# A change to a kernel

A Trainium2 kernel in Tile. Each change is traced through the code before it is run; then its result is given, and at the end why.

## The inputs

From the reference program:

~~~python
D_MODEL = 1024
BATCH = 1
SEQ = 512
DEPTH = 1
GRID_W = 64
N_HEADS = 8
HEAD_DIM = 64
ATTN_WIDTH = N_HEADS * HEAD_DIM
CONV_WIDTH = D_MODEL // 2
CONV_K = 3
WIN_ROWS_MAX = 8
WIN_COLS = 16
Q_COL_BLOCK = 16
KEY_COL_SPAN = 32
D_FF = 4 * D_MODEL
EPS = 1e-6
NEG_INF = -1e30
PROJ_SPLITS = [ATTN_WIDTH, ATTN_WIDTH, ATTN_WIDTH, CONV_WIDTH, CONV_WIDTH, CONV_WIDTH, D_MODEL]
PROJ_WIDTH = 3 * ATTN_WIDTH + 3 * CONV_WIDTH + 2 * D_MODEL
DEPTH_2 = 2
N_A_LAYERS = DEPTH_2 // 2
N_B_LAYERS = DEPTH_2 - N_A_LAYERS
D_FF_2 = 2816
RMS_EPS = 1e-6
RWKV_HEAD = 64
RWKV_HEADS = D_MODEL // RWKV_HEAD
DECAY_LORA = 64
AAA_LORA = 64
GATE_LORA = 128
GN_EPS = 64e-5
ATT_HEAD = 64
Q_HEADS = D_MODEL // ATT_HEAD
KV_HEADS = 4
GROUP = Q_HEADS // KV_HEADS
WINDOW = 128
BLOCK = 128
KV_WIDTH = KV_HEADS * ATT_HEAD
MASK_VALUE = -1e30
_drawn_inputs = setup_inputs
def setup_inputs(seed=0):
    out = dict(first_inputs(seed))
    for name, value in second_inputs(seed + 1).items():
        if name != "x":
            out[name + "_2"] = value
    return out
def setup_inputs(seed=0):
    import zlib
    import numpy as np
    out = dict(_drawn_inputs(seed))
    spreads = {}
    factors = {'q_norm_g': 8.0,
     'k_norm_g': 8.0,
     'rwkv_w1_2': 8.0,
     'rwkv_w2_2': 8.0,
     'rwkv_gn_b_2': 3.492,
     'attn_b_q_2': 8.0}
    for name, (base, spread) in spreads.items():
        noise = np.random.default_rng([zlib.crc32(name.encode()), seed]).standard_normal(out[name].shape)
        drawn = base * np.exp(spread * noise) if base else spread * noise
        out[name] = __import__('jax').numpy.asarray(drawn.astype(out[name].dtype))
    for name, factor in factors.items():
        out[name] = (out[name] * factor).astype(out[name].dtype)
    return out
~~~

## The kernel

This version passes the check below. Parts that the changes do not touch are left out, as marked.

~~~python
import bisect
import heapq
import math
from contextlib import ExitStack
import numpy as np
import concourse.bass as bass
import concourse.tile as tile
from concourse import mybir
from concourse._compat import with_exitstack
F32 = mybir.dt.float32
F32R = mybir.dt.float32r
I32 = mybir.dt.int32
AF = mybir.ActivationFunctionType
ALU = mybir.AluOpType
AX = mybir.AxisListType
PSUM = bass.MemoryType.PSUM
P = 128
T = 512
D = 1024
DC = D // P
NEG = -1e30
NA = 56
WARM = 6
BEFORE = 44
SLACKS = {"gn_task": 6.0, "prep": 2.5, "scan_task": 2.0}
GROUPS = ((0, 7), (7, 15), (15, 22))
BANKS = {"m": 4, "t": 4}
URGENT = {"task": 1000, "gn_task": 1000, "run": 1000}
_VEC = {}
def _vec_layout():
    col = 0
    for name, n in [
        ("norm1_g", 8), ("norm2_g", 8), ("norm_g", 96), ("conv_w", 12), ("qk_g", 2), ("mu", 48),
        ("a0", 8), ("k_a", 8), ("r_k", 8), ("gn_g", 8), ("gn_b", 8), ("kv_norm_g", 8),
        ("b_k", 2), ("b_q", 8), ("b_o", 8),
    ]:
        _VEC[name] = col
        col += n
    return col
NVEC = _vec_layout()
C_ID, C_ONES, C_BONES, C_UBLK, C_MA, C_SWA, C_SEL = 0, 128, 256, 384, 512, 640, 896
NCST = C_SEL + 1
R_KK, R_BV, R_SINK = 0, 1024, 1280
NROW = R_SINK + 16
class _Lane:
    def __init__(self):
        self.s, self.e = [], []
    def place(self, ready, dur):
        s, e = self.s, self.e
        i, t = bisect.bisect_right(e, ready), ready
        if i < len(s) and s[i] <= t:
            t, i = e[i], i + 1
        first, begin = i, t
        while i < len(s) and s[i] - t < dur:
            dur -= s[i] - t
            t, i = e[i], i + 1
        t += dur
        end = t
        if i > first or (first > 0 and e[first - 1] >= begin):
            if first > 0 and e[first - 1] >= begin:
                first -= 1
                begin = s[first]
            end = max(t, e[i - 1])
        s[first:i] = [begin]
        e[first:i] = [end]
        return t
class _Emit:
    SLACK = 1.1
    RINGS = {"wr": 3, "wh": 5, "wl": 5}
    def __init__(self):
        self.now, self.q, self.n, self.inside = 0.0, [], 0, False
        self.seq, self.begun = {}, set()
        self.last = self.hot = 0.0
        self.lanes = {k: _Lane() for k in ("act", "vt", "gp", "hw", "dma")}
        self.w, self.r, self.slot, self.ring, self.banks = {}, {}, {}, {}, {k: [] for k in BANKS}
        self.slots = None
        self.urgent = 0
        self.shape, self.pos = (128, 128), (0, 0)
    @staticmethod
    def keys(ap):
        name = ap.tensor.name
        width = ap.ap[0][0]
        if ap.space == bass.MemoryType.DRAM or width < 512:
            return [name]
        c0 = ap.offset % width
        c1 = c0 + sum((n - 1) * s for s, n in ap.ap[1:])
        return [(name, i) for i in range(c0 * 2 // width, c1 * 2 // width + 1)]
    def ready(self, aps):
        return max((self.w.get(k, 0.0) for ap in aps for k in self.keys(ap)), default=0.0)
    def avail(self, aps):
        return max((self.slot.get(ap.tensor.name, 0.0) if ap.space == PSUM else self.ready([ap]) for ap in aps), default=0.0)
    def new(self, ap, tag):
        name, t = ap.tensor.name, 0.0
        if tag in self.RINGS:
            ring = self.ring.setdefault(tag, [])
            if len(ring) >= self.RINGS[tag]:
                t = self.r.get(ring[-self.RINGS[tag]], 0.0)
            ring.append(name)
        elif tag in BANKS:
            banks = self.banks[tag]
            if len(banks) == BANKS[tag]:
                old = min(banks, key=lambda n: self.r.get(n, 1e9))
                t = self.r.get(old, 0.0)
                banks.remove(old)
            banks.append(name)
        elif tag == "a" and self.slots is not None and self.slots:
            t = heapq.heappop(self.slots)
        self.slot[name] = t
        for k in self.keys(ap):
            self.w[k] = t
    def free(self, tiles, n):
        if self.slots is not None:
            for t in [self.r.get(ap.tensor.name, 0.0) for ap in tiles] + [self.now] * n:
                heapq.heappush(self.slots, t)
    def gate(self, outs, t):
        return max([t] + [self.seq.get(ap.tensor.tag, 0.0) for ap in outs if self.is_new(ap)])
    @staticmethod
    def is_dram(ap):
        return ap.space == bass.MemoryType.DRAM
    def is_new(self, ap):
        return not self.is_dram(ap) and ap.tensor.name not in self.begun
    def begin(self, outs, t):
        for ap in outs:
            if self.is_new(ap):
                self.begun.add(ap.tensor.name)
                self.seq[ap.tensor.tag] = max(self.seq.get(ap.tensor.tag, 0.0), t)
    def done(self, outs, aps, t, lat):
        for ap in aps:
            n = ap.tensor.name
            self.r[n] = max(self.r.get(n, 0.0), t)
        for ap in outs:
            for k in self.keys(ap):
                self.w[k] = max(self.w.get(k, 0.0), t + lat) if self.is_dram(ap) else t + lat
    def op(self, eng, name, outs, ins):
        n = 1
        for d in (ins[0] if name == "tensor_reduce" else outs[0]).shape[1:]:
            n *= d
        small = sum(ap.shape[-1] == 1 for ap in ins[1:] if len(ap.shape) == 2)
        if eng == "act":
            dur = (0.05 if ins[0].space == PSUM else 0.094) + n / 1200.0 + 0.093 * small
        elif eng == "gp":
            dur = 0.14 + n * (0.0021 if name == "tensor_tensor" else 0.0002 if name == "memset" else 0.0035)
        else:
            fast = name == "memset" or (name in ("tensor_scalar", "tensor_copy") and ins[0].space != PSUM)
            dur = 0.07 + n / (1920.0 if fast else 960.0) + 0.06 * (small > 0)
        ready = self.gate(outs, self.ready(outs + ins))
        t = self.lanes[eng].place(ready, dur)
        if self.urgent:
            t = min(t, ready + dur + 0.2)
        self.begin(outs, t - dur)
        self.done(outs, outs + ins, t, 0.1)
    def dma(self, out, in_):
        n = 4
        for d in out.shape:
            n *= d
        t = self.lanes["hw"].place(self.gate([out], self.ready([in_] if self.is_dram(out) else [out, in_])), 0.46)
        self.begin([out], t - 0.46)
        t = self.lanes["dma"].place(t + 0.6, n / 340e3 + 0.05)
        self.done([out], [out, in_], t, 1.4)
    def tile_time(self, out, lhsT, dur):
        rows, cols = (ap.ap[0][1] for ap in (lhsT, out))
        shape = (64 if rows == 64 else 32 if rows <= 32 else 128, 64 if cols == 64 else 32 if cols <= 32 else 128)
        pos = (lhsT.offset // lhsT.ap[0][0], out.offset // out.ap[0][0])
        if shape != self.shape:
            dur += 0.09
        elif pos != self.pos:
            dur *= 0.5
        self.shape, self.pos = shape, pos
        return dur
    def pe(self, out, ins, dur):
        start = max(self.now, self.avail([out] + ins))
        if start > self.last + 2.0:
            self.hot = start
        if start < self.hot + 3.0:
            dur *= 2
        self.now = self.last = start + dur
        self.done([out], ins, self.now, 0.25)
    def spawn(self, gen):
        handle = {"done": False}
        self.n += 1
        heapq.heappush(self.q, (self.now, self.n, gen, handle))
        return handle
    def _one(self):
        due, _, gen, handle = heapq.heappop(self.q)
        self.now = max(self.now, due)
        self.urgent = URGENT.get(gen.__name__, 0)
        try:
            wait = next(gen)
        except StopIteration:
            handle["done"] = True
            return
        finally:
# ... lines 193 to 195 left out
        else:
            due = max(self.now, self.avail(wait) + (SLACKS.get(gen.__name__, self.SLACK) if isinstance(wait, tuple) else 0.0))
        self.n += 1
        heapq.heappush(self.q, (due, self.n, gen, handle))
    def need(self, *aps):
        if self.inside:
            return
        t = self.avail(aps)
        self.inside = True
        while self.q and self.q[0][0] <= max(t, self.now):
            self._one()
        self.inside = False
    def until(self, cond):
        assert not self.inside
        self.inside = True
        while not cond():
            self._one()
        self.inside = False
class _Engine:
    def __init__(self, em, tc, eng, name):
        self.em, self.tc, self.eng, self.name = em, tc, eng, name
    def __getattr__(self, op):
        fn = getattr(self.eng, op)
        def call(*args, **kw):
            named = [("out" if i == 0 else "in", v) for i, v in enumerate(args)] + list(kw.items())
            aps = [(k, v) for k, v in named if isinstance(v, bass.AP)]
            outs = [v for k, v in aps if k in ("out", "accum_out")]
            ins = [v for k, v in aps if k not in ("out", "accum_out")]
            if op == "dma_start":
                self.em.dma(outs[0], ins[0])
            else:
                self.em.op(self.name, op, outs, ins)
            if not self.em.urgent or op == "dma_start":
                return fn(*args, **kw)
            with self.tc.high_priority(offset=self.em.urgent):
# ... lines 231 to 233 left out
def tile_net(ctx: ExitStack, tc: tile.TileContext, a: dict, out: bass.AP, dbg=None, stop=None):
    nc = tc.nc
    dbg = dbg or {}
    cpool = ctx.enter_context(tc.tile_pool(name="cpool", bufs=1))
    apool = ctx.enter_context(tc.tile_pool(name="apool", bufs=NA))
    wpool = ctx.enter_context(tc.tile_pool(name="wpool", bufs=5))
    spool = ctx.enter_context(tc.tile_pool(name="spool", bufs=24))
    hpool = ctx.enter_context(tc.tile_pool(name="hpool", bufs=8))
    psum = ctx.enter_context(tc.tile_pool(name="psum", bufs=1, space=PSUM))
    dram = ctx.enter_context(tc.tile_pool(name="dram", bufs=1, space=bass.MemoryType.DRAM))
    uid = [0]
    def nm(s):
        uid[0] += 1
        return f"{s}{uid[0]}"
    live, peak = [0], [0]
    def A(dt=F32):
        live[0] += 1
        peak[0] = max(peak[0], live[0])
        t_ = apool.tile([P, T], dt, tag="a", name=nm("a"))
        em.new(t_, "a")
        return t_
    def free(*tiles, n=0):
        live[0] -= len(tiles) + n
        em.free(tiles, n)
    def room(n):
        return live[0] + n <= NA
    def S():
        return spool.tile([P, 64], F32, tag="s", name=nm("s"))
    def H():
        return HX()[:, 0:256]
    def HX():
        return hpool.tile([P, 260], F32, tag="h", name=nm("h"))
    def PS(side=None):
        tag = "t" if (em.inside if side is None else side) else "m"
        t_ = psum.tile([P, T], F32, tag=tag, name=nm(tag), bufs=BANKS[tag])
        em.new(t_, tag)
        return t_
    def dump(name, ap):
        if name in dbg:
            dma(out=dbg[name], in_=ap)
    em = _Emit()
    vt, gp, act = _Engine(em, tc, nc.vector, "vt"), _Engine(em, tc, nc.gpsimd, "gp"), _Engine(em, tc, nc.scalar, "act")
    dma = _Engine(em, tc, nc.sync, "sync").dma_start
    MUL, ADD, SUB, MAX = ALU.mult, ALU.add, ALU.subtract, ALU.max
    HALF = (slice(0, 256), slice(256, 512))
    FULL = slice(0, 512)
    cst = cpool.tile([P, NCST], F32, name="cst")
    vec = cpool.tile([P, NVEC], F32, name="vec")
    row = cpool.tile([P, NROW], F32, name="row")
    ident = cst[:, C_ID : C_ID + 128]
    ones = cst[:, C_ONES : C_ONES + 128]
    onecol = cst[:, C_ONES : C_ONES + 1]
    bones = cst[:, C_BONES : C_BONES + 128]
    ublk = cst[:, C_UBLK : C_UBLK + 128]
    mA = cst[:, C_MA : C_MA + 128]
    swam = cst[:, C_SWA : C_SWA + 256]
    def V(name, i=0):
        c = _VEC[name] + i
        return vec[:, c : c + 1]
    def mm(out_, lhsT, rhs, start=True, stop=True):
        nc.tensor.matmul(out_, lhsT=lhsT, rhs=rhs, start=start, stop=stop)
        n = 1
        for d in rhs.shape[1:]:
            n *= d
        m = lhsT.shape[-1]
        dur = 0.0025 + (max(n, 2 * m if m > 64 else m) if rhs.dtype == F32R else n * 4) / 2400.0
        em.pe(out_, [lhsT, rhs], em.tile_time(out_, lhsT, dur))
    def mm3(ps, sh, sl, mh, ml, start, stop):
        mm(ps, sh, mh, start, False)
        mm(ps, sh, ml, False, False)
        mm(ps, sl, mh, False, stop)
    def transpose(out_, in_):
        nc.tensor.transpose(out_, in_, ident[: in_.shape[0], : in_.shape[0]])
        em.pe(out_, [in_], em.tile_time(out_, in_, 0.11))
    def tt(eng, out_, in0, in1, op):
        eng.tensor_tensor(out=out_, in0=in0, in1=in1, op=op)
    def copy(out_, in_, scale=None):
        if scale is None:
            act.activation(out=out_, in_=in_, func=AF.Copy)
        else:
            act.activation(out=out_, in_=in_, func=AF.Copy, scale=scale)
    def wload(src, n, rows=P, eng=None):
        raw = wpool.tile([P, 1024], F32, tag="wr", name=nm("wr"), bufs=3)
        hi = wpool.tile([P, 1024], F32R, tag="wh", name=nm("wh"))
        lo = wpool.tile([P, 1024], F32R, tag="wl", name=nm("wl"))
        for t_, tag in ((raw, "wr"), (hi, "wh"), (lo, "wl")):
            em.new(t_, tag)
        dma(out=raw[:rows, :n], in_=src)
        copy(hi[:rows, :n], raw[:rows, :n])
        tt(eng or vt, lo[:rows, :n], raw[:rows, :n], hi[:rows, :n].bitcast(F32), SUB)
        return hi, lo
    def split_into(pair, src, cols=FULL, scale=None, eng=None):
        hi, lo = pair[0][:, cols], pair[1][:, cols]
        copy(hi, src, scale)
        if scale is None:
            tt(eng or vt, lo, src, hi.bitcast(F32), SUB)
        else:
            vt.scalar_tensor_tensor(out=lo, in0=src, scalar=scale, in1=hi.bitcast(F32), op0=MUL, op1=SUB)
    def pair():
        return A(F32R), A(F32R)
    def split(src, scale=None, eng=None):
        pr = pair()
        split_into(pr, src, FULL, scale, eng)
        return pr
    def gemm(ps, w, n, ks, xs, cols=FULL, first=None, last=None, eng=None):
        first, last = ks[0] if first is None else first, ks[1] - 1 if last is None else last
        hi, lo = wload(w[n, :, ks[0] * 128 : ks[1] * 128], (ks[1] - ks[0]) * 128, eng=eng)
        for k in range(*ks):
            sl = slice((k - ks[0]) * 128, (k - ks[0] + 1) * 128)
            em.need(ps[:, cols], hi[:, sl], lo[:, sl], xs[k][0][:, cols], xs[k][1][:, cols])
            mm3(ps[:, cols], hi[:, sl], lo[:, sl], xs[k][0][:, cols], xs[k][1][:, cols], k == first, k == last)
    def gemm_head(w, ns, xs, ready):
        pss = [PS() for _ in ns]
        ws = [wload(w[n], 1024) for n in ns]
        for hf in range(2):
            em.until(lambda: ready(hf))
            cols = HALF[hf]
            for k in range(DC):
                sl = slice(k * 128, (k + 1) * 128)
                for ps, (hi, lo) in zip(pss, ws):
                    em.need(ps[:, cols], hi[:, sl], lo[:, sl], xs[k][0][:, cols], xs[k][1][:, cols])
                    mm3(ps[:, cols], hi[:, sl], lo[:, sl], xs[k][0][:, cols], xs[k][1][:, cols], k == 0, k == DC - 1)
        return pss
# ... lines 357 to 370 left out
    def rsqrt_(y, v, tmp):
        vt.tensor_scalar(out=y.bitcast(I32), in0=v.bitcast(I32), scalar1=1, scalar2=None, op0=ALU.logical_shift_right)
        vt.tensor_scalar(out=y.bitcast(I32), in0=y.bitcast(I32), scalar1=-1.0, scalar2=float(0x5F3759DF), op0=MUL, op1=ADD)
        for _ in range(3):
            vt.scalar_tensor_tensor(out=tmp, in0=y, scalar=-0.5, in1=y, op0=MUL, op1=MUL)
            tt(vt, tmp, tmp, v, MUL)
            vt.scalar_tensor_tensor(out=y, in0=tmp, scalar=1.5, in1=y, op0=ADD, op1=MUL)
    class Stat:
        def __init__(self, eps=1e-6, pre=None, post=None):
            self.acc, self.rb, self.s = A(), None, S()
            self.y = self.s[:, 0:4]
            self.first, self.ready = [True, True], [False, False]
            self.eps, self.pre, self.post = eps, pre, post
        def add(self, src, cols=FULL, eng=None):
            hs = [hf for hf in range(2) if cols in (FULL, HALF[hf])]
            if self.first[hs[0]]:
                act.activation(out=self.acc[:, cols], in_=src, func=AF.Square)
                for hf in hs:
                    self.first[hf] = False
            else:
                q = A()
                act.activation(out=q[:, cols], in_=src, func=AF.Square)
                tt(eng or gp, self.acc[:, cols], self.acc[:, cols], q[:, cols], ADD)
                free(q)
        def task(self, hf, bcast=True):
# ... lines 396 to 408 left out
            rsqrt_(y, v, t_)
            if self.pre is not None or self.post is not None:
                vt.scalar_tensor_tensor(out=y, in0=y, scalar=1.0 if self.post is None else self.post,
                                        in1=ones[:, 0:2] if self.pre is None else self.pre[:, b], op0=MUL, op1=MUL)
# ... lines 413 to 422 left out
            self.ready[hf] = True
        def all(self):
            return self.ready[0] and self.ready[1]
    def when(cond, fn):
        def g():
            while not cond():
                yield 0.25
            fn()
        return em.spawn(g())
    def attention(units, depth):
        state = {"next": 0, "busy": 0}
        def run(u):
            yield from u()
            state["busy"] -= 1
        while state["next"] < len(units) or state["busy"]:
            while state["busy"] < depth and state["next"] < len(units):
                em.spawn(run(units[state["next"]]))
                state["next"] += 1
                state["busy"] += 1
            yield 0.1
# ... lines 443 to 449 left out
    for c in range(DC):
        x.append(A())
        dma(out=x[c], in_=a["x"][:, c * T : (c + 1) * T])
        if c == 0:
# ... lines 454 to 458 left out
        if c == 0:
            xs.append(split(x[0], V("norm1_g", 0)))
    dma(out=cst, in_=a["cst"])
    xs += [split(x[c], V("norm1_g", c)) for c in range(1, DC)]
# ... lines 463 to 468 left out
    def squared():
        t_ = S()
        tt(vt, t_[:, 0:4], y1, y1, MUL)
        y1s.append(t_)
    when(st.all, squared)
    def qk_part(part, pss):
        raw, ss = [], S()
        for j in range(4):
# ... lines 477 to 479 left out
            vt.tensor_copy(r, pss[j])
            raw.append(r)
            vt.tensor_reduce(out=ss[:, 8 * j : 8 * j + 8], in_=sq.rearrange("p (h d) -> p h d", h=8), axis=AX.X, op=ADD)
        while not y1s:
            yield 0.25
        s2 = S()
# ... lines 486 to 495 left out
        for c in range(4):
# ... lines 497 to 501 left out
            copy(t_, ps, V("qk_g", part))
            qkT[part].append(t_)
    qkT = [[], []]
    hs = []
    for part in range(2):
        pss = [PS() for _ in range(4)]
        gemm_n(pss, a["w_qkv"][part], xs, first=wq if part == 0 else {})
        hs.append(em.spawn(qk_part(part, pss)))
    dma(out=row, in_=a["row"])
    pss = [PS() for _ in range(4)]
    gemm_n(pss, a["w_qkv"][2], xs)
    em.until(st.all)
    rb = st.rb
    vN = []
    for j in range(4):
        t_ = A()
        copy(t_, pss[j], y1[:, j : j + 1])
        vN.append(t_)
    vg = {0: vN[0], 2: vN[1], 4: vN[2], 6: vN[3]}
    for g in (1, 3, 5):
# ... lines 522 to 524 left out
        vg[g] = t_
    em.until(lambda: all(h_["done"] for h_ in hs))
    qT, kT = qkT
    G0 = (0, 1, 3, 4)
    VAR = (0, 1, 1, 2)
    ya = [None] * 4
    bias_t, po_t = {}, {}
    def na_unit(hp, j):
        HE = [(e, slice(64 * e, 64 * e + 64)) for e in range(2)]
        def unit():
            for hd in (2 * hp, 2 * hp + 1):
                if hd not in bias_t:
                    bias_t[hd] = bias_p.tile([P, 768], F32, tag="bias", name=nm("bias"))
# ... lines 538 to 549 left out
            for e in range(2):
                vt.reciprocal(out=st_[:, 4 + e : 5 + e], in_=st_[:, 2 + e : 3 + e])
                vt.tensor_scalar(out=s2[e], in0=s2[e], scalar1=st_[:, 4 + e : 5 + e], scalar2=None, op0=MUL)
            yield tuple(s2)
            pt = PS()
            for e in range(2):
# ... lines 556 to 574 left out
    with tc.tile_pool(name="bpool", bufs=4) as bias_p:
# ... lines 576 to 578 left out
        for i in range(4):
# ... lines 580 to 589 left out
            def tap(o, s, w):
                vt.scalar_tensor_tensor(out=cv[:, o[0] : o[1]], in0=z[:, s[0] : s[1]], scalar=w,
                                        in1=cv[:, o[0] : o[1]], op0=MUL, op1=ADD)
# ... lines 593 to 599 left out
            tt(gp, t_, t_, cv, MUL)
            yb.append(split(t_, eng=gp))
        em.until(lambda: att["done"])
    def rows_first(ap):
        return ap.rearrange("p (c r) -> p r c", r=8)
    def natural(ap):
        return ap.rearrange("p (r c) -> p r c", c=64)
    for n in range(DC):
        sg = []
        for m in range(2):
# ... lines 610 to 613 left out
            act.activation(out=t_, in_=t_, func=AF.Sigmoid)
            sg.append(t_)
        hi, lo = wload(a["w_br"][n], 1024)
        for m, ys in enumerate((ya, yb)):
# ... lines 618 to 624 left out
        mg.append(split(t_, eng=gp))
# ... lines 626 to 631 left out
        def __init__(self, gname=None, gidx=0):
            self.gname, self.gidx = gname, gidx
            self.xs = [pair() for _ in range(DC)] if gname else None
            self.st = Stat()
            self.n = [0, 0]
        def add(self, c, cols=FULL):
            if self.xs:
                split_into(self.xs[c], h[c][:, cols], cols, V(self.gname, self.gidx + c))
            self.st.add(h[c][:, cols], cols)
            for hf in range(2):
                if cols in (FULL, HALF[hf]):
                    self.n[hf] += 1
                    if self.n[hf] == DC:
                        em.spawn(self.st.task(hf))
        def full(self, hf):
            return self.n[hf] == DC
# ... lines 648 to 668 left out
        def mlp_hidden(j, ps):
            r = A()
            act.activation(out=r, in_=ps, func=AF.Relu)
            vt.scalar_tensor_tensor(out=r, in0=ps, scalar=0.0, in1=r, op0=MAX, op1=MUL)
            hid[j] = split(r, eng=gp)
# ... lines 674 to 689 left out
        def mlp_out(n, ps, cols):
            t_ = A()
            tt(vt, t_[:, cols], ps[:, cols], r2[:, cols], MUL)
            tt(vt, h[n][:, cols], t_[:, cols], h[n][:, cols], ADD)
            if gi == 3:
                en2.add(n, cols)
# ... lines 696 to 715 left out
    def post_norm(hf, o, so, gidx, on_h):
        yield from so.task(hf)
        cols = HALF[hf]
        for c in range(DC):
            oc = o[c] if o[c].shape[1] == 256 else o[c][:, cols]
            tt(gp if c % 4 == 3 else vt, oc, oc, so.rb[:, cols], MUL)
            vt.scalar_tensor_tensor(out=h[c][:, cols], in0=oc, scalar=V("norm_g", gidx + c),
                                    in1=h[c][:, cols], op0=MUL, op1=ADD)
            on_h(c, cols)
            if c % 2:
                yield 0.0
    class Finish:
        def __init__(self, h, en):
            self.h, self.en = h, en
            self.o, self.h_t = {}, {}
            em.spawn(self.turn())
        def turn(self):
            for j in range(4):
                while not self.en.full(j // 2):
                    yield 0.25
                for c in range(2):
                    ps, hs = PS(), self.h[4 * c : 4 * c + 4]
                    yield (ps, *hs)
                    for i in range(4):
                        transpose(ps[:, i * 128 : (i + 1) * 128], hs[i][:, j * 128 : (j + 1) * 128])
                    self.h_t[j, c] = A()
                    copy(self.h_t[j, c], ps)
        def group(self, lo_, hi_, hid, halves):
            def x_of(k, j):
                if lo_ == 0:
                    xh, xl, b = *hid[k], j
                else:
                    xh, xl, b = *halves[j // 2][k], j % 2
                return xh[:, b * 128 : (b + 1) * 128], xl[:, b * 128 : (b + 1) * 128]
# ... lines 750 to 764 left out
            def step(k, j):
                (xh, xl), (hi, lo) = x_of(k, j), ws[k]
                em.need(pss[j], xh, xl, hi, lo)
                mm3(pss[j], xh, xl, hi, lo, k == ks[0], k == ks[1] - 1)
            def load(k):
                n = min(2, ks[1] - k)
                hi, lo = wload(a["w_out_t"][c][:, k * 512 : (k + n) * 512], n * 512)
                for i in range(n):
                    ws[k + i] = hi[:, i * 512 : (i + 1) * 512], lo[:, i * 512 : (i + 1) * 512]
# ... lines 774 to 815 left out
    def ffn(layer, i, en, on_h=None, on_last=None):
# ... lines 817 to 825 left out
        for lo_, hi_ in GROUPS:
            hid, waits = {}, []
            def hidden(j, pg, pu):
# ... lines 829 to 834 left out
                def fn():
                    s_ = A()
                    tt(vt, s_, pg, st.rb, MUL)
                    act.activation(out=s_, in_=s_, func=AF.Silu)
                    tt(vt, s_, pu, s_, MUL)
                    if lo_ == 0:
                        split_into(hid[j], s_, eng=gp)
                    else:
                        for hf in range(2):
                            split_into(halves[hf][j], s_[:, HALF[hf]], slice(0, 256), eng=gp)
                if st.all():
                    fn()
                else:
                    waits.append(when(st.all, fn))
            js = list(range(lo_, hi_))
            if lo_ == 0:
# ... lines 851 to 854 left out
            for j in js:
                if j >= 3:
                    em.until(lambda: all(w_["done"] for w_ in waits))
                pg, pu = PS(), PS()
                gemm(pg, w_in, j, (0, 8), en.xs)
# ... lines 860 to 886 left out
    def spill(dst, t_):
        dma(out=dst, in_=t_)
    en_kv, en_f = None, None
    def on_h3(c, cols):
        nonlocal en_kv
        if en_kv is None:
            en_kv = Entry("kv_norm_g")
        en_kv.add(c, cols)
    hsp = dram.tile([DC, P, T], F32, name="hsp")
    lgd, kd_, kkd, vtd, bond = ({(q, j): dram.tile([P, T], F32, name=f"{n_}{q}{j}") for q in range(2) for j in range(4)}
                                for n_ in ("lg", "kt", "kkt", "vt", "bon"))
    rd, ad, gd = ([dram.tile([DC, P, 256], F32, name=f"{n_}{hf}") for hf in range(2)] for n_ in ("rd", "ad", "gd"))
    vd = [dram.tile([256, D], F32, name=f"vd{hf}") for hf in range(2)]
    def fetch(src):
        t_ = A()
        dma(out=t_, in_=src)
        return t_
    def fetch_q(d, q, j):
        t_ = A()
        dma(out=t_.rearrange("p (q t) -> p q t", q=4),
                          in_=d[j // 2][4 * q : 4 * q + 4, :, (j % 2) * 128 : (j % 2 + 1) * 128].rearrange("q p t -> p q t"))
        return t_
    def rwkv(on_h):
        nonlocal h
        live[0] = BEFORE
# ... lines 912 to 914 left out
        R_, W_, K_, V_, A_, G_ = range(6)
        LORA = {W_: ("w1", 64), A_: ("a1", 64), G_: ("g1", 128)}
        ORDER = [(0, K_), (0, W_), (0, A_), (0, R_), (0, V_), (0, G_), (1, K_), (1, W_), (1, A_), (1, R_), (1, V_), (1, G_)]
        LAST_A = [x for x in ORDER if x[0] == 0][-1]
        mixed = {x: [] for x in ORDER}
        made, used, flags = [0], [0], {}
        AHEAD = 8
        EARLY = 10
        MARGIN = [2]
        turn = [0]
        def alt():
            turn[0] += 1
            return gp if turn[0] % 2 else vt
# ... lines 928 to 941 left out
        def norm_task(hf):
            cols = HALF[hf]
            while not en_r.st.ready[hf]:
                yield 0.25
            yield [en_r.st.rb[:, cols],]
# ... lines 947 to 963 left out
        def mix_task():
            for hf, i in ORDER:
                for c in range(DC):
                    while made[0] >= used[0] + (AHEAD if (hf, i) in ORDER[:4] else 8) or (hf, c) not in ud or not room(MARGIN[0]):
                        yield 0.25
                    mixed[hf, i].append(mix_chunk(i, c, hf))
                    made[0] += i not in LORA or c % 2
                    if hf == 1 and i == ORDER[-1][1]:
                        free(ud[1, c])
                    if hf == 0 and (hf, i) == LAST_A:
                        free(ud[0, c])
                    yield mixed[hf, i][max(c - 2, 0)]
        for hf in range(2):
            em.spawn(norm_task(hf))
# ... lines 978 to 980 left out
        em.slots = [0.0] * (NA - live[0])
        def take(hf, i, k):
            em.until(lambda: len(mixed[hf, i]) > k)
            return mixed[hf, i][k]
        def token_major(w, i, hf):
# ... lines 986 to 1000 left out
        def lora1(w, m, hf, i):
            ps = PS()
            for k in range(DC):
                x_ = take(hf, i, k)[0]
                w_ = w[k * m // 512][:, k * m % 512 : k * m % 512 + m]
                em.need(ps[:m, HW], w_, x_)
                mm(ps[:m, HW], w_, x_, k == 0, k == DC - 1)
                if k % 2:
                    used[0] += 1
                    free(x_)
            mixed[hf, i] = None
            return ps
        def kkrow(wh):
            return row[:, R_KK + 512 * wh : R_KK + 512 * wh + 512]
        def keys_task(hf, pss):
            kraw, ss = [], S()
            for n, ((wh, jj), ps) in enumerate(pss.items()):
                t_, sq = A(), A()
                copy(t_, ps)
                kraw.append(t_)
                tt(vt, sq, ps, kkrow(wh), MUL)
                act.activation(out=sq, in_=sq, func=AF.Square)
# ... lines 1023 to 1070 left out
        def load_raw(src, n, rows=P):
            ts = [A() for _ in range(0, n, 512)]
            for i, t_ in enumerate(ts):
                dma(out=t_[:rows, :], in_=src[:, 512 * i : 512 * i + 512])
            return ts
        def lora2(hf, w, rows, mid, done_):
            ws = load_raw(a[w], 1024, rows)
            for n in range(DC):
                p2 = PS()
                w_ = ws[n // 4][0:rows, (n % 4) * 128 : (n % 4 + 1) * 128]
                yield (p2, w_, mid)
                mm(p2[:, HW], w_, mid[0:rows, :])
                done_(n, p2)
            free(*ws)
        def a_task(hf, ps):
            x_ = A()
            mid = x_[:, HW]
            copy(mid[0:64, :], ps[0:64, HW])
            def fin(n, p2):
                t_ = H()
                act.activation(out=t_, in_=p2[:, HW], func=AF.Sigmoid, bias=V("a0", n))
                spill(ad[hf][n], t_)
            yield from lora2(hf, "a2", 64, mid, fin)
            free(x_)
            flags["a", hf] = True
        def g_task(hf, ps):
            x_ = A()
            mid = x_[:, HW]
            act.activation(out=mid, in_=ps[:, HW], func=AF.Sigmoid)
            def fin(n, p2):
                t_ = H()
                copy(t_, p2[:, HW])
                spill(gd[hf][n], t_)
            yield from lora2(hf, "g2", 128, mid, fin)
            free(x_)
            flags["g", hf] = True
# ... lines 1107 to 1123 left out
        E, ARB, BKN, TT, PC, F = {}, {}, {}, {}, {}, {}
        done = {"prep": -1, "scan": [-1, -1], "z": [-1, -1]}
        fsc = [dram.tile([2, 32, 1024], F32, name=f"fsc{j}") for j in range(4)]
        xsc = [dram.tile([2, 8, 128, 64], F32, name=f"xsc{j}") for j in range(4)]
# ... lines 1128 to 1133 left out
        def prep(q, j):
# ... lines 1135 to 1153 left out
            def tv(t_, pr, c, x0=0, x1=64):
                return t_.rearrange("p (q c t) -> p q c t", q=4, c=2)[pr, :, c, x0:x1]
# ... lines 1156 to 1203 left out
                vt.scalar_tensor_tensor(out=rk[:, ps_], in0=r_[:, ps_], scalar=V("r_k", 4 * q + p), in1=k2[:, ps_], op0=MUL, op1=MUL)
            free(r_, k2)
            prepped[0] += 1
            if prepped[0] % 2 == 0:
                em.spawn(inverse(j))
            em.spawn(bonus(q, j, rk))
        def bonus(q, j, rk):
            while not flags.get(("v", j // 2, q)):
                yield 0.3
            vT = fetch(vtd[q, j])
            yield [vT, rk]
            pbn = PS()
            yield (pbn, rk)
            mm(pbn, bones, rk)
            tt(vt, vT, pbn, vT, MUL)
            spill(bond[q, j], vT)
            free(vT, rk)
        def inverse(j):
            at = ipool.tile([P, 1024], F32, tag="iat", name=nm("iat"))
            X = A()
            for w in range(2):
                dma(out=at[64 * w : 64 * w + 64, :], in_=fsc[j].rearrange("b u f -> (b u) f"))
            gp.memset(X, 0.0)
            for w in range(2):
                gp.memset(X[64 * w : 64 * w + 64, w:T:34], 1.0)
            yield [at, X]
            X4, A4 = X.rearrange("u (k i) -> u k i", i=32), at.rearrange("u (k i) -> u k i", k=32)
            for i in range(31):
                m, r = 31 - i, i // 2 + 1
                sh = [P, r, m]
                tmp = H()
                o = tmp[:, 0 : r * m].rearrange("u (k i) -> u k i", i=m)
                xo = X4[:, 0:r, i + 1 : 32]
                tt(gp, o, X4[:, 0:r, i : i + 1].broadcast_to(sh), A4[:, i : i + 1, i + 1 : 32].broadcast_to(sh), MUL)
                tt(gp, xo, xo, o, ADD)
                if i % 2:
                    yield [xo,]
            xd = xsc[j].rearrange("q u (e b k w) (c i) -> b w c (q u e) k i", e=2, b=2, w=2, c=2)
            for w in range(2):
                for b in range(2):
                    p0 = 64 * w + 32 * b
                    dma(out=xd[b, w, b], in_=X4[p0 : p0 + 32])
            free(X)
            tiles = []
            for q in range(2):
                t_ = A()
                dma(out=t_.rearrange("p (u i) -> p u i", u=8), in_=xsc[j][q].rearrange("u p i -> p u i"))
                tiles.append(t_)
            RA, RB = ([slice(64 * e + o_, 64 * e + o_ + 32) for e in range(2)] for o_ in (0, 32))
            UE = [(u, e, slice(u * 32, u * 32 + 32)) for u in range(8) for e in range(2)]
            for q in range(2):
                t_, f = tiles[q], F.pop((q, j))
                t8 = t_.rearrange("p (u i) -> p u i", u=8)
                pt = PS()
                yield (pt, t_)
                for u, e, cs in UE:
                    mm(pt[RA[e], cs], t8[RA[e], u, 0:32], ident[RA[e], RA[e]])
                t11 = H()
                for e in range(2):
                    copy(t11[RA[e], :], pt[RA[e], 0:256])
                pg = PS()
                yield (pg, t11)
                for u, e, cs in UE:
                    mm(pg[RB[e], cs], f[RA[e], u * 64 + 32 : u * 64 + 64], t11[RA[e], cs])
                g_ = H()
                for e in range(2):
                    copy(g_[RB[e], :], pg[RB[e], 0:256])
                pw = PS()
                yield (pw, g_)
                for u, e, cs in UE:
                    mm(pw[RA[e], cs], g_[RB[e], cs], t8[RB[e], u, 32:64])
                for e in range(2):
                    copy(t8[RA[e], :, 32:64], pw[RA[e], 0:256].rearrange("p (u i) -> p u i", u=8))
                TT[q, j] = t_
                free(f)
        prepped, scanned = [0], [0]
        def prep_task():
            for n in range(8):
                j, q = n // 2, n % 2
                hf = j // 2
                while not all(flags.get(n_) for n_ in (("k", hf, q), ("lg", hf), ("a", hf), ("r", hf, q))):
                    yield 0.3
                while n >= prepped[0] + 2 or not room(12):
                    yield 0.3
                em.spawn(prep(q, j))
                yield 0.3
        zq = {}
        def gn_task(q, j, py):
            while ("g", j // 2) not in flags:
                yield 0.3
            bon, gg = fetch(bond[q, j]), fetch_q(gd, q, j)
            yn = A()
            y4 = yn.rearrange("p (q e d) -> p q e d", q=4, e=2)
            for e in range(2):
                copy(y4[:, :, e, :], py[e].rearrange("p (q d) -> p q d", q=4))
            y3 = yn.rearrange("p (h d) -> p h d", h=8)
            s = S()
            mean, v, f, tmp = (s[:, 8 * i : 8 * i + 8] for i in range(4))
            vt.tensor_reduce(out=mean, in_=y3, axis=AX.X, op=ADD)
            vt.tensor_scalar(out=mean, in0=mean, scalar1=1.0 / 64, scalar2=None, op0=MUL)
            tt(gp, y3, y3, mean.unsqueeze(2).broadcast_to([P, 8, 64]), SUB)
# ... lines 1305 to 1330 left out
            free(y_)
            done["z"][q] = j
        Y = {}
        def scan_task(q):
            snat = py = None
            def SV():
                return ipool.tile([P, T], F32, tag="sv", name=nm("sv"), bufs=7)
# ... lines 1338 to 1340 left out
            for c in range(8):
                j, par = c // 2, c % 2
                while (q, j) not in TT or not flags.get(("v", j // 2, q)):
                    yield 0.5
                pc3 = PC[q, j][:, 0:8].rearrange("p (q c) -> p q c", q=4)[:, :, par : par + 1]
# ... lines 1346 to 1399 left out
                def yo(e, p):
                    return py[e][par * 64 : par * 64 + 64, p * 64 : p * 64 + 64]
# ... lines 1402 to 1411 left out
                if par == 1:
                    em.spawn(gn_task(q, j, py))
                    free(TT.pop((q, j)), ARB.pop((q, j)))
                    PC.pop((q, j))
                    scanned[0] += 1
        em.spawn(prep_task())
        def receptance(hf):
# ... lines 1419 to 1436 left out
        def post(hf, o, hs, so):
            yield from so.task(hf)
            for c in range(DC):
                tt(gp if c % 4 == 3 else vt, o[c], o[c], so.rb[:, HALF[hf]], MUL)
                vt.scalar_tensor_tensor(out=hs[c], in0=o[c], scalar=V("norm_g", 24 + c), in1=hs[c], op0=MUL, op1=ADD)
                dma(out=hs1[c, :, HALF[hf]], in_=hs[c])
                hv[hf].add(c, hs[c])
                if c % 2:
                    free(o[c], hs[c])
                    yield 0.0
        def w_o(hf):
            em.until(lambda: min(done["z"]) >= 2 * hf + 1)
            if not hv:
                so, st1 = Stat(), Stat()
                hv.extend(Half(st1, hf_, 32) for hf_ in range(2))
                hv.append(so)
            so = hv[2]
            xz = [tuple(t_[:, (k % 2) * 256 : (k % 2 + 1) * 256] for t_ in zq[hf, k // 2]) for k in range(DC)]
            o, hs = [], []
            for n in range(DC):
# ... lines 1457 to 1461 left out
                cc = slice((n % 2) * 256, (n % 2 + 1) * 256)
                o.append(t_[:, cc])
                hs.append(h_[:, cc])
                copy(o[n], ps[:, HW])
                so.add(o[n], HALF[hf], eng=vt)
# ... lines 1467 to 1470 left out
        for n, (hf, i) in enumerate(ORDER):
            for nxt in ORDER[n : n + 2]:
                if nxt[1] in LORA and nxt not in raw:
                    w, m = LORA[nxt[1]]
                    raw[nxt] = load_raw(a[w], 8 * m)
            if not hv and n >= EARLY and min(done["z"]) >= 1:
                w_o(0)
            if i in LORA:
# ... lines 1479 to 1494 left out
        for step in steps:
            if not second and (step == "second" or min(done["z"]) >= 3):
                w_o(1)
                second = True
# ... lines 1499 to 1505 left out
    hs1 = dram.tile([DC, P, T], F32, name="hs1")
    HW = slice(0, 256)
    class Half:
        def __init__(self, st, hf, gidx):
            self.st, self.hf, self.gidx, self.xs = st, hf, gidx, []
        def add(self, c, src):
            x_ = A(F32R)
            self.xs.append((x_[:, HW], x_[:, 256:512]))
            split_into(self.xs[c], src, HW, V("norm_g", self.gidx + c))
            self.st.add(src, HALF[self.hf])
            if self.full():
                em.spawn(self.st.task(self.hf))
        def full(self):
            return len(self.xs) == DC
    def ffn_halves(layer, i, hv, on_h):
        g0 = 48 * layer + (0 if i == 0 else 32)
# ... lines 1522 to 1524 left out
        o, hid, tiles = ([], []), ({}, {}), []
# ... lines 1526 to 1536 left out
            def hidden(hf, ps):
                def fn():
                    s_, x_ = H(), A(F32R)
                    tt(vt, s_, ps[:, HW], st.rb[:, HALF[hf]], MUL)
                    act.activation(out=s_, in_=s_, func=AF.Silu)
                    tt(vt, s_, ps[:, 256:512], s_, MUL)
                    hid[hf][j] = (x_[:, HW], x_[:, 256:512])
                    split_into(hid[hf][j], s_, HW, eng=gp)
                return when(lambda: st.ready[hf], fn)
            return [hidden(hf, ps) for hf, ps in zip(hfs, pss)]
        def rows_out(n, hf, gi):
# ... lines 1548 to 1550 left out
            if gi == 0:
                if n % 2 == 0:
                    tiles.append(A())
                o[hf].append(tiles[-1][:, (n % 2) * 256 : (n % 2 + 1) * 256])
                copy(o[hf][n], ps[:, HW])
            else:
# ... lines 1557 to 1559 left out
        def group_in(gi, hfs):
            ws = []
            for j in range(*groups[gi]):
                ws += rows_in(j, hfs)
                if len(ws) > 2:
                    em.until(lambda: all(w_["done"] for w_ in ws[:-2]))
                yield None
            em.until(lambda: all(w_["done"] for w_ in ws))
        for hf in range(2):
            if hf == 1:
# ... lines 1570 to 1584 left out
    with tc.tile_pool(name="ipool", bufs=1) as ipool:
# ... lines 1586 to 1592 left out
    kvpool = ctx.enter_context(tc.tile_pool(name="kvpool", bufs=1))
# ... lines 1594 to 1607 left out
    for n in range(2):
# ... lines 1609 to 1611 left out
        for e in range(2):
# ... lines 1613 to 1615 left out
            kd.append(tuple(kvpool.tile([P, T], F32R, name=nm("kd")) for _ in range(2)))
            split_into(kd[-1], d)
    for j in range(4):
        t_ = kvpool.tile([P, 256], F32, name=nm("vsh"))
# ... lines 1620 to 1623 left out
    def on_h4(c, cols):
        nonlocal en_a
        if en_a is None:
            en_a = Entry("norm_g", 48 + 16)
        en_a.add(c, cols)
# ... lines 1629 to 1636 left out
    HP = (slice(0, 64), slice(64, 128))
    def q_out(n, ps):
        def fn():
            t_, lo = A(), A(F32R)
            tt(vt, t_, ps, en_a.st.rb, MUL)
            act.activation(out=t_, in_=t_, func=AF.Identity, scale=0.125, bias=bq[:, n : n + 1])
            qts[n] = pair()
            for e in range(2):
                hi = qts[n][e][HP[e], :]
                copy(hi, t_[HP[e], :])
                tt(gp, lo[HP[e], :], t_[HP[e], :], hi.bitcast(F32), SUB)
                dma(out=qts[n][e][HP[1 - e], :].bitcast(F32), in_=lo[HP[e], :].bitcast(F32))
            q_ready[n] = True
# ... lines 1650 to 1726 left out
    same = (i[:, None] // 64) == (i[None, :] // 64)
# ... lines 1728 to 1750 left out
def _wt(w):
    k, n = w.shape
    return np.ascontiguousarray(w.reshape(k // 128, 128, n // 128, 128).transpose(2, 1, 0, 3).reshape(n // 128, 128, k))
def _wn(w, ncol=512):
    k, n = w.shape
    return np.ascontiguousarray(w.reshape(k // 128, 128, n // ncol, ncol).transpose(2, 1, 0, 3).reshape(n // ncol, 128, -1))
def _cols(v):
    return v.reshape(-1, 128).T
# ... lines 1759 to 1765 left out
    def put(name, arr):
        c = _cols(arr)
        vec[:, _VEC[name] : _VEC[name] + c.shape[1]] = c
# ... lines 1769 to 1817 left out
def unpack(o):
    return np.ascontiguousarray(o.reshape(P, 4, D).transpose(1, 0, 2).reshape(1, T, D))
def kernel(**inputs):
# ... lines 1821 to 1826 left out
    for name, arr in packed.items():
        arrays[f"in_{name}_dram"] = arr
        aps[name] = nc.dram_tensor(f"in_{name}_dram", arr.shape, F32, kind="ExternalInput").ap()
    out = nc.dram_tensor("out_0_dram", (P, DC * T), F32, kind="ExternalOutput").ap()
# ... lines 1831 to 1835 left out
~~~

## The check

Each version is built for the chip and then run in the instruction-level simulator with its race detector on. The run must end, and the outputs must be finite and agree with the reference within bounds. A version can fail by a data race, a semaphore race, a deadlock, NaN or inf, wrong values, a read of memory that it has not written, or a refusal by the build. The simulator fills memory that was never written with NaN and refuses most reads of bytes that still belong to an earlier tile. Tile gives a tile its slot at its first write; tiles of one tag take their slots in the order in which the code first writes them, while other ready work may be reordered; a deadlock over slots is found when the kernel is built. The race detector takes semaphore waits and drains, with what follows from them, as order. Queue order serves between TensorE's matmuls and transposes, except in the row-tile case below; on another engine it does not order a compute instruction's write after an earlier compute instruction's read, whatever the distance. It also counts as data races, when nothing orders them, two engines on one PSUM bank and 32-partition quadrant, reads included; two matmuls from different row tiles of one tiling mode into one bank and quadrant; and two Pool instructions in which different Q7 cores both read or both write the same 16 partitions, the cores being counted from each operand's start partition. A wait on an engine's compute instruction covers its earlier compute instructions. Most reads of SBUF or PSUM bytes last written under another tensor's name are refused, padding included.

## Change 1, to the kernel above

~~~diff
--- before.py
+++ after.py
@@ -64,6 +64,7 @@
         s[first:i] = [begin]
         e[first:i] = [end]
         return t
+LOG = []
 class _Emit:
     SLACK = 1.1
     RINGS = {"wr": 3, "wh": 5, "wl": 5}
@@ -137,18 +138,19 @@
             n *= d
         small = sum(ap.shape[-1] == 1 for ap in ins[1:] if len(ap.shape) == 2)
         if eng == "act":
-            dur = (0.05 if ins[0].space == PSUM else 0.094) + n / 1200.0 + 0.093 * small
+            dur = (0.05 if ins[0].space == PSUM else 0.094) + max(n, 32) / 1200.0 + 0.093 * small
         elif eng == "gp":
-            dur = 0.14 + n * (0.0021 if name == "tensor_tensor" else 0.0002 if name == "memset" else 0.0035)
+            dur = 0.2 + n * (0.0026 if name == "tensor_tensor" else 0.0002 if name == "memset" else 0.0035)
         else:
             fast = name == "memset" or (name in ("tensor_scalar", "tensor_copy") and ins[0].space != PSUM)
-            dur = 0.07 + n / (1920.0 if fast else 960.0) + 0.06 * (small > 0)
+            slow = n < 1024 and not fast and all(ap.space != PSUM for ap in outs + ins)
+            dur = max(0.12, 0.07 + n / (1920.0 if fast else 560.0 if slow and len(ins) > 2 else 780.0 if slow else 960.0) + 0.06 * (small > 0))
         ready = self.gate(outs, self.ready(outs + ins))
         t = self.lanes[eng].place(ready, dur)
         if self.urgent:
             t = min(t, ready + dur + 0.2)
         self.begin(outs, t - dur)
-        self.done(outs, outs + ins, t, 0.1)
+        self.done(outs, outs + ins, t, 0.2)
     def dma(self, out, in_):
         n = 4
         for d in out.shape:
@@ -169,6 +171,7 @@
         return dur
     def pe(self, out, ins, dur):
         start = max(self.now, self.avail([out] + ins))
+        LOG.append((start, out.tensor.name, tuple(i_.tensor.name for i_ in ins), ins[-1].dtype == F32R, out.shape, ins[0].shape))
         if start > self.last + 2.0:
             self.hot = start
         if start < self.hot + 3.0:
@@ -296,7 +299,7 @@
         for d in rhs.shape[1:]:
             n *= d
         m = lhsT.shape[-1]
-        dur = 0.0025 + (max(n, 2 * m if m > 64 else m) if rhs.dtype == F32R else n * 4) / 2400.0
+        dur = 0.0134 * (1 if rhs.dtype == F32R else 2) + (max(n, 2 * m if m > 64 else m) if rhs.dtype == F32R else n * 4) / 2400.0
         em.pe(out_, [lhsT, rhs], em.tile_time(out_, lhsT, dur))
     def mm3(ps, sh, sl, mh, ml, start, stop):
         mm(ps, sh, mh, start, False)
@@ -304,7 +307,7 @@
         mm(ps, sl, mh, False, stop)
     def transpose(out_, in_):
         nc.tensor.transpose(out_, in_, ident[: in_.shape[0], : in_.shape[0]])
-        em.pe(out_, [in_], em.tile_time(out_, in_, 0.11))
+        em.pe(out_, [in_], em.tile_time(out_, in_, 0.22))
     def tt(eng, out_, in0, in1, op):
         eng.tensor_tensor(out=out_, in0=in0, in1=in1, op=op)
     def copy(out_, in_, scale=None):
@@ -1283,7 +1286,7 @@
                 hf = j // 2
                 while not all(flags.get(n_) for n_ in (("k", hf, q), ("lg", hf), ("a", hf), ("r", hf, q))):
                     yield 0.3
-                while n >= prepped[0] + 2 or not room(12):
+                while n >= prepped[0] + 2 or not room(15):
                     yield 0.3
                 em.spawn(prep(q, j))
                 yield 0.3
~~~

### Trace

1. The diff, hunk by hunk.
- Hunk 1 adds the Python list `LOG = []`; no device memory.
- Hunk 2 changes modelled durations in `_Emit.op` for `act`, `gp` and `vt`, and the latency passed to `self.done` from 0.1 to 0.2. It touches `self.w`, `self.r`, `self.seq` and the lanes.
- Hunk 3 appends a tuple to `LOG` in `_Emit.pe`, reading `.tensor.name`, `.dtype` and `.shape`.
- Hunk 4 changes the fixed term of the matmul estimate in `mm`.
- Hunk 5 changes the transpose estimate from 0.11 to 0.22.
- Hunk 6 changes `room(12)` to `room(15)` in `prep_task`; it concerns tag "a" of `apool`, `bufs=NA`, 56 slots.

2. Can hunk 3 raise while tracing? `mm` passes `[lhsT, rhs]` and `transpose` passes `[in_]`, so `ins[-1]` and `ins[0]` exist. All are access patterns, and `op` and `mm` already read `.shape`, `.dtype` and `.tensor.name` from the same objects. `start` is defined on the line above. It closes.

3. Can hunk 2 raise? `all(ap.space != PSUM for ap in outs + ins)` adds two lists. For a `vt` memset `fast` is true and `not fast` stops the evaluation. The `act` branch's `ins[0]` is unchanged. The numbers:
- `tt(vt, lo, raw, hi, SUB)` in `wload` with n = 1024: `slow` is false, 1.137 as before.
- `split_into` with a `V(...)` scale, n = 512, three inputs: before 0.07 + 0.533 + 0.06 = 0.663, now 0.07 + 0.914 + 0.06 = 1.044.
- `rsqrt_` on two columns: before about 0.072, now 0.12.
- `gp` tensor_tensor, n = 512: before 1.215, now 1.531.
- F32R matmul, n = 512: 0.216 becomes 0.227. Fp32 matmul, n = 64: 0.109 becomes 0.133.
All are positive, so `_Lane.place` still terminates.

4. What do these numbers reach? `_Engine.call` hands `fn(*args, **kw)` the same operands whatever the estimate. The estimates set `due` in the heap and `t` in `need`, hence which generator runs next. No operand, dtype, engine or `start`/`stop` flag is edited; the emission order changes. One possible exception is `alt()`: its counter alternates `gp` and `vt` by call order, and its callers are left out.

5. Can reordering remove a semaphore? The kernel writes none by hand; Tile derives them from each tile's access history in program order. So a new order is safe if every reader is still emitted after its writer. The question becomes whether any reader is placed by modelled time alone.

6. The printed guards, one at a time.
- `bonus` waits on `flags.get(("v", j // 2, q))` before `fetch(vtd[q, j])`.
- `a_task` sets `flags["a", hf] = True` after `yield from lora2(...)` has emitted all eight spills, and `prep_task` tests it with "k", "lg" and "r".
- `scan_task` waits on `(q, j) not in TT`, and `TT[q, j] = t_` comes after the last copy into `t8`.
- `hidden` uses `when(lambda: st.ready[hf], fn)`; `take` uses `em.until` on the list length; `w_o` waits for `min(done["z"]) >= 2 * hf + 1`.
These are state guards and hold under any clock, apart from the one in `w_o`, which also needs the `gn_task`s of one q to end in order.

7. Is `inverse(j)` started only after both writers of `fsc[j]`? It is spawned when `prepped[0] % 2 == 0`. `prep_task` allows `n < prepped[0] + 2`. Trip: n = 0, 1 start; one finishes, `prepped` = 1, n = 2 starts. If n = 2 finished before n = 1, `prepped` = 2 would spawn `inverse(1)` with `prep(1, 1)` not begun, a read of unwritten DRAM. Against it: n = 2 starts only after a complete `prep` has ended, runs the same sequence, and needs the flags of its own inputs. If n = 0 finished first, n = 1 has a head start of its own elapsed run. `room(15)` spaces the starts at least as far apart when tiles are scarce, which shortens that head start but keeps start order. The body of `prep` is left out, so the order is likely and not proven.

8. Is `bond[q, j]` written before `gn_task` fetches it? `gn_task` tests only `("g", j // 2) not in flags`, then runs `fetch(bond[q, j])`. `bonus` is spawned at the end of `prep`, polls the "v" flag every 0.3, yields twice, then spills. `gn_task(q, j)` is spawned at `par == 1`, after two scan chunks which need the same "v" flag and `TT[q, j]`. `inverse` alone has 62 `gp` operations, each now at least 0.2, so over 12 units. If the flag comes last, two scan chunks still stand against one fetch and one matmul. The margin rests on time, and the slower estimates lengthen the longer path more.

9. Can `room(15)` never come true? It needs `live[0] <= 41` where 44 sufficed. `rwkv` opens with `live[0] = BEFORE`, 44, and the following lines, left out, adjust it. A permanent false would spin `em.until` while tracing. Holders: `ud` tiles, released by `mix_task`; mixed chunks, capped at 8 ahead; results of earlier `prep` calls, released by `free(TT.pop((q, j)), ARB.pop((q, j)))` and `free(f)`. For odd n, `inverse(j)` needs both preps, so n = 1 must start while n = 0's results are held; the main thread keeps consuming `mixed` independently until a wait on `done["z"]`. The guard `min(done["z"]) >= 1` on `w_o(0)` inside the loop does not block. At n = 7 `ud` is freed and older scans can finish. The full count cannot be formed from the printed lines. A stricter threshold lowers pressure on the real 56 slots.

10. Can the new order deadlock PSUM tag "t", 4 slots? `inverse` takes one bank after each `yield (pt, t_)` and drains it before its next yield; `bonus` one; `scan_task` holds `py[0]`, `py[1]` over two chunks for each q, from allocation lines that are left out. Slots are given at first write, in code order. In the printed tasks the first write and its draining copy lie between the same two yields: `mm(pbn, bones, rk)` then `tt(vt, vT, pbn, vT, MUL)`; `mm(p2...)` then `done_(n, p2)`. Those banks release without waiting on a later tile of the tag, apart from the `H()` slot the copy needs. `H()` has 8 slots; `t11` and `g_` each live across one yield, while a concurrent `inverse` takes two `tmp` tiles per resume and reads each at once. A long-lived tile holds one slot and the others recycle. No cycle shows.

11. Row-tile conflicts: the matmuls into `pt`, `pg`, `pw` are emitted in one uninterrupted loop, writing `RA[e]` or `RB[e]`, different quadrants for e = 0, 1. Their neighbours within a bank are unchanged by the clock.

12. Weighing. No instruction is added or removed and the arithmetic per tile is the same. No fault is certain. The possible ones, ranked: a slot deadlock or endless wait from the new interleaving and `room(15)`, decided in left-out lines; then a stale read through the `prepped[0] % 2` trigger. The riskiest access is `inverse`'s load of `fsc[j]`, bounded by `n >= prepped[0] + 2`. The forecast is a pass, with deadlock the main alternative.

Verdict before the run: it passes the check (chance of passing: 66 in 100).

### Result

The version deadlocked.

~~~text
DeadlockException: Deadlock detected!
Tile iat1875_10504 (needed by I-10506, InstDMACopy from kernel.py::232) is waiting for a slot of tag 'iat' of pool 'ipool' (bufs=1); all of that tag's slots are held by iat1725_9938.
Tile wh2099_11556 (needed by I-11559, InstActivation from kernel.py::232) is waiting for a slot of tag 'wh' of pool 'wpool' (bufs=5); all of that tag's slots are held by wh1961_10816, wh2046_11202, wh2058_11283, wh2083_11427, wh2090_11481.
Tile wr2169_11956 (needed by I-11959, InstDMACopy from kernel.py::232) is waiting for a slot of tag 'wr' of pool 'wpool' (bufs=3); all of that tag's slots are held by wr2098_11555, wr2142_11828, wr2156_11894.
If the tiles on a line above must be live at the same time, raise bufs= for their tag or give some of them another tag.
  line 1834, in kernel: with _tile.TileContext(nc) as tc:
~~~

## Trying a fix

The message's first line has iat1875_10504 waiting for the only `iat` slot, held by iat1725_9938: two `inverse` generators overlap. After the first `yield [at, X]`, the older makes `tmp` and reads `at` over 31 steps, pausing after every odd step. Nothing stops the newer one from emitting its `at` load and `tmp` writes in between. Those `tmp` writes need iat1875, yet precede the older task's later `tmp` tiles in tag `h` order; the older task needs these to finish reading iat1725. That closes a cycle. Change 1 likely exposed it by raising the `gp` estimate to `0.2 + n * 0.0026`. The `wh` and `wr` lines are likely downstream. One repair is to emit one task's last `at` read before the next load. A second 4 KiB buffer would strain SBUF; a busy flag costs none.

~~~diff
--- before.py
+++ after.py
@@ -1223,6 +1223,9 @@
             free(vT, rk)
         def inverse(j):
+            X = A()
+            while inverting[0]:
+                yield 0.3
+            inverting[0] = True
             at = ipool.tile([P, 1024], F32, tag="iat", name=nm("iat"))
-            X = A()
             for w in range(2):
                 dma(out=at[64 * w : 64 * w + 64, :], in_=fsc[j].rearrange("b u f -> (b u) f"))
@@ -1242,4 +1245,5 @@
                 if i % 2:
                     yield [xo,]
+            inverting[0] = False
             xd = xsc[j].rearrange("q u (e b k w) (c i) -> b w c (q u e) k i", e=2, b=2, w=2, c=2)
             for w in range(2):
@@ -1281,4 +1285,5 @@
                 free(f)
         prepped, scanned = [0], [0]
+        inverting = [False]
         def prep_task():
             for n in range(8):
~~~

With the flag, every read of one `iat` tile is emitted before the next tile's load, so bufs=1 suffices whatever the estimates. `X = A()` stays before the wait, so the `live` count still reserves it. The older task waits for nothing of the newer one and always clears the flag. The risk is that a delayed `inverse` keeps preparation tiles longer, and a stall on `room` or another slot cycle among left-out lines appears. A pass is more likely. Chance of passing: 75 in 100.

The patched version passed the check.

The run confirms that the flag, with `room(15)` and all new estimates kept, cures the fault for the check; the patched version was not run on a chip. It does not show which estimate set the fault off. It gives up interleaved emission of two loops. The printed tiles of `cpool`, `apool`, `wpool`, `spool`, `hpool` and `ipool` already come to about 205 KiB per partition, against about 208 KiB usable by the Trainium skill's page "SBUF — State Buffer", so a second 4 KiB `iat` buffer would not fit. The link through tag `h` is inferred: the message has no line for that tag, and the pass bears out the overlap, not that link. Emitting the last `at` read before the next load is one sufficient repair; a cycle needs more than the reverse emission order. `gn_task` still fetches `bond[q, j]` with no flag from `bonus`, a place to mend.

## Why change 1 failed

Two `inverse` generators shared the one slot of tag `iat`. A tile that waits for a slot is harmless while the holder's remaining work can still run, since other ready work may be reordered. It deadlocks when that remaining work needs something ordered behind the waiting tile, here by inference the `tmp` tiles of tag `h`. Emitting the last read of one `iat` tile before the first write of the next rules this out. Before the change nothing printed made one `inverse` wait for another; likely only the modelled clock kept the loops apart. The patch puts a state guard in the clock's place.

On a chip. The build stops while the instructions are being ordered, so no program exists and nothing reaches a chip.

The trace in hindsight. None of the steps visited tag "iat". Step 10 examined PSUM tag "t" and `H()`, and wrote "a concurrent `inverse` takes two `tmp` tiles per resume and reads each at once", then "No cycle shows". It accepted two live `inverse` generators without listing what each holds. The printed `tc.tile_pool(name="ipool", bufs=1)` and `tag="iat"` with no `bufs=` give one slot, held across 16 yields: one after the load and 15 in the loop.

Step 5 narrowed the question to "every reader is still emitted after its writer", which omits slot lifetimes. Step 8 observed that `inverse` takes "over 12 units" (62 × 0.2 = 12.4) but used that only as margin for `bond`; the same lengthening widens the window for overlap. Its count of 62 covers the loop alone; the three `gp.memset` calls make 65. Step 7 checked when `inverse(j)` may start against `prep`, never against the previous `inverse`; its trigger `prepped[0] % 2 == 0` has no such condition.

Step 12 ranked a slot deadlock first but called it "decided in left-out lines", while the tile, its pool and the loop are printed. The pass of the patched version with `room(15)` kept shows that the threshold needs no reverting once the loops are kept apart.

To carry over. When a change alters the time estimates that decide how generators interleave their emission, list every tag whose slots a generator holds across a `yield`. Check that the slots cover all the instances that can overlap, that a state guard and not modelled time limits the overlap, or that a holder's remaining work needs nothing ordered behind a tile that waits for its slot.
